# A change to a kernel

A Trainium2 kernel in Tile. Each change is traced through the code before it is run; then its result is given, and at the end why.

## The inputs

From the reference program:

~~~python
D_MODEL = 1024
BATCH = 1
SEQ = 512
DEPTH = 2
N_MIXERS = 2
MLA_HEADS = 8
MLA_Q_LORA = 256
MLA_KV_LORA = 256
MLA_NOPE = 128
MLA_ROPE = 64
MLA_V = 128
ROPE_THETA = 10000.0
Q_BLOCK = 128
HGRN_HEADS = 8
HGRN_DK = D_MODEL // HGRN_HEADS
HGRN_DV = D_MODEL // HGRN_HEADS
HGRN_CHUNK = 64
D_FF = ((8 * D_MODEL // 3 + 255) // 256) * 256
D_PLE = 256
LN_EPS = 1e-5
RMS_EPS = 1e-6
DEEPNORM_ALPHA = (2 * DEPTH) ** 0.25
DEEPNORM_BETA = (8 * DEPTH) ** -0.25
N_MLA_LAYERS = (DEPTH + N_MIXERS - 1) // N_MIXERS
N_HGRN_LAYERS = DEPTH // N_MIXERS
kernel_name = 'hybrid_mla_hgrn2_deepnorm_ple'
_drawn_inputs = setup_inputs
def setup_inputs(seed: int = 0) -> dict:
    key = jax.random.key(seed)
    ks = jax.random.split(key, 24)
    def w(k, shape, fan_in, scale=1.0):
        return jax.random.normal(k, shape, jnp.float32) * (fan_in ** -0.5) * scale
    def gain(k, shape):
        return 1.0 + 0.05 * jax.random.normal(k, shape, jnp.float32)
    def bias(k, shape):
        return 0.02 * jax.random.normal(k, shape, jnp.float32)
    NM, NH = N_MLA_LAYERS, N_HGRN_LAYERS
    return {
        'x': jax.random.normal(ks[0], (BATCH, SEQ, D_MODEL), jnp.float32),
        'p': jax.random.normal(ks[1], (DEPTH, BATCH, SEQ, D_PLE), jnp.float32),
        'positions': jnp.tile(jnp.arange(SEQ, dtype=jnp.int32)[None, :], (BATCH, 1)),
        'mla_w_dqkv': w(ks[2], (NM, D_MODEL, MLA_Q_LORA + MLA_KV_LORA + MLA_ROPE), D_MODEL),
        'mla_q_norm': gain(ks[3], (NM, MLA_Q_LORA)),
        'mla_kv_norm': gain(ks[4], (NM, MLA_KV_LORA)),
        'mla_w_uq': w(ks[5], (NM, MLA_Q_LORA, MLA_HEADS * (MLA_NOPE + MLA_ROPE)), MLA_Q_LORA),
        'mla_w_ukv': w(ks[6], (NM, MLA_KV_LORA, MLA_HEADS * (MLA_NOPE + MLA_V)), MLA_KV_LORA),
        'mla_w_o': w(ks[7], (NM, MLA_HEADS * MLA_V, D_MODEL), MLA_HEADS * MLA_V, DEEPNORM_BETA),
        'hgrn_w_in': w(ks[8], (NH, D_MODEL, 2 * HGRN_HEADS * HGRN_DK + 2 * HGRN_HEADS * HGRN_DV), D_MODEL),
        'hgrn_lb_logits': 0.1 * jax.random.normal(ks[9], (DEPTH, HGRN_HEADS * HGRN_DK), jnp.float32),
        'hgrn_out_norm': gain(ks[10], (NH, HGRN_HEADS * HGRN_DV)),
        'hgrn_w_o': w(ks[11], (NH, HGRN_HEADS * HGRN_DV, D_MODEL), HGRN_HEADS * HGRN_DV, DEEPNORM_BETA),
        'ffn_w_in': w(ks[12], (DEPTH, D_MODEL, 2 * D_FF), D_MODEL),
        'ffn_w_down': w(ks[13], (DEPTH, D_FF, D_MODEL), D_FF, DEEPNORM_BETA),
        'ln_mix_g': gain(ks[14], (DEPTH, D_MODEL)),
        'ln_mix_b': bias(ks[15], (DEPTH, D_MODEL)),
        'ln_ffn_g': gain(ks[16], (DEPTH, D_MODEL)),
        'ln_ffn_b': bias(ks[17], (DEPTH, D_MODEL)),
        'ple_w_proj': w(ks[18], (DEPTH, D_PLE, D_MODEL), D_PLE),
        'ple_w_gate': w(ks[19], (DEPTH, D_MODEL, D_MODEL), D_MODEL),
    }
def setup_inputs(seed=0):
    import zlib
    import numpy as np
    out = dict(_drawn_inputs(seed))
    spreads = {}
    factors = {'mla_q_norm': 8.0, 'mla_kv_norm': 8.0, 'hgrn_lb_logits': 8.0, 'hgrn_out_norm': 6.011}
    for name, (base, spread) in spreads.items():
        noise = np.random.default_rng([zlib.crc32(name.encode()), seed]).standard_normal(out[name].shape)
        drawn = base * np.exp(spread * noise) if base else spread * noise
        out[name] = __import__('jax').numpy.asarray(drawn.astype(out[name].dtype))
    for name, factor in factors.items():
        out[name] = (out[name] * factor).astype(out[name].dtype)
    return out
~~~

## The kernel

This version passes the check below. Parts that the changes do not touch are left out, as marked.

~~~python
import math
from contextlib import ExitStack
import numpy as np
import concourse.bacc as bacc
import concourse.bass as bass
import concourse.tile as tile
from concourse import mybir
from concourse._compat import with_exitstack
from concourse.bass_utils import run_bass_kernel_spmd
from concourse.masks import make_identity
F32 = mybir.dt.float32
F32R = mybir.dt.float32r
# ... lines 13 to 18 left out
P = 128
S = 512
D = 1024
NT = S // P
KC = D // P
DEPTH = 2
H = 8
NOPE = 128
ROPE = 64
HALF = ROPE // 2
DFF = 2816
NF = DFF // P
LN_EPS = 1e-5
RMS_EPS = 1e-6
ALPHA = (2 * DEPTH) ** 0.25
SM_SCALE = (NOPE + ROPE) ** -0.5
# ... lines 35 to 41 stand in the diff
    getcontext().prec = 60
    pi = Decimal("3.14159265358979323846264338327950288419716939937510582097494")
    t = (Decimal(2) ** e) / (2 * pi)
    t -= t.to_integral_value(rounding="ROUND_HALF_EVEN")
    out = []
    for bits in (12, 24, 36):
        w = (t * 2 ** bits).to_integral_value(rounding="ROUND_HALF_EVEN") / Decimal(2) ** bits
        out.append(float(w))
        t -= w
    return out
# ... lines 52 to 63 stand in the diff
        self.ps = pool("ps", bufs=4, space=bass.MemoryType.PSUM)
        self.n = 0
        self.pend = []
    def nm(self, s):
        self.n += 1
# ... lines 69 to 76 stand in the diff
        return self.sm.tile(shape, dt, tag=tag, bufs=bufs, name=self.nm(tag))
    def split(self, hi, lo, src, eng=None):
        self.nc.scalar.activation(hi, src, AF.Copy)
        (eng or self.nc.vector).tensor_tensor(out=lo, in0=src, in1=hi.bitcast(F32), op=ALU.subtract)
    def unit(self, src, pool=False):
        raw = self.wp.tile([P, 1024], F32, tag="raw", bufs=3, name=self.nm("raw"))
        self.nc.sync.dma_start(raw, src)
        hi = self.wp.tile([P, 1024], F32R, tag="whi", bufs=5, name=self.nm("whi"))
        lo = self.wp.tile([P, 1024], F32R, tag="wlo", bufs=5, name=self.nm("wlo"))
        self.split(hi, lo, raw, self.nc.gpsimd if pool else None)
        return hi, lo
    def mm3(self, ps, a, b, start, stop):
        mm = self.nc.tensor.matmul
        mm(ps, a[0], b[0], start=start, stop=False)
        mm(ps, a[0], b[1], start=False, stop=False)
        mm(ps, a[1], b[0], start=False, stop=stop)
    def rstd(self, src, mul, eps, n):
        nc = self.nc
        v = self.small([P, n], tag="rv")
        nc.vector.tensor_scalar(out=v, in0=src, scalar1=mul, scalar2=eps, op0=ALU.mult, op1=ALU.add)
        r = self.small([P, n], tag="rr")
        nc.gpsimd.tensor_tensor(out=r, in0=v, in1=self.mhalf[:, :n], op=ALU.pow)
        return r
    def consts(self):
        nc, cst = self.nc, self.cst
        warm = self.small([P, 1], tag="warm", bufs=1)
        nc.vector.memset(warm, 0.0)
        nc.scalar.activation(warm, warm, AF.Sin)
        self.mhalf = cst.tile([P, 8], F32, name="mhalf")
        nc.vector.memset(self.mhalf, -0.5)
        self.ident = cst.tile([P, P], F32, name="ident")
        make_identity(nc, self.ident)
        self.identb = cst.tile([P, P], BF16, name="identb")
        nc.vector.tensor_copy(self.identb, self.ident)
        self.cmask = cst.tile([P, P], BF16, name="cmask")
# ... lines 112 to 114 left out
        self.cmask_r = cst.tile([P, P], BF16, name="cmask_r")
# ... lines 116 to 118 left out
        self.lmask = cst.tile([P, NLEV, 2, P // 2], U8, name="lmask")
        self.lb = cst.tile([P, H], F32, name="lb")
# ... lines 121 to 131 left out
    def rope_tables(self, pos, invf):
        v = self.nc.vector
        W = [P, NT, HALF]
        cs = self.mid([P, 2, NT, HALF], tag="mb")
# ... lines 136 to 141 left out
        first = True
        for e in (20, 8, -4):
# ... lines 144 to 150 left out
            if first:
                v.tensor_copy(acc, prod)
            else:
                v.tensor_tensor(out=acc, in0=acc, in1=prod, op=ALU.add)
            first = False
            for w in c[1:]:
                v.scalar_tensor_tensor(out=acc, in0=pc, scalar=w, in1=acc, op0=ALU.mult, op1=ALU.add)
        v.scalar_tensor_tensor(out=acc, in0=rem, scalar=1.0 / (2 * math.pi), in1=acc, op0=ALU.mult, op1=ALU.add)
        lim = 0.49999997
        for dst, shift in ((self.cos, 0.25), (self.sin, 0.0)):
            v.tensor_scalar(out=prod, in0=acc, scalar1=shift, scalar2=None, op0=ALU.add)
            v.tensor_scalar(out=frac, in0=prod, scalar1=1.5 * 2.0 ** 23, scalar2=1.5 * 2.0 ** 23, op0=ALU.add, op1=ALU.subtract)
            v.tensor_tensor(out=prod, in0=prod, in1=frac, op=ALU.subtract)
            v.tensor_scalar(out=prod, in0=prod, scalar1=lim, scalar2=-lim, op0=ALU.min, op1=ALU.max)
            self.nc.scalar.activation(dst, prod, AF.Sin, scale=2 * math.pi)
    def lower_bounds(self, lg):
        v = self.nc.vector
        t = lambda tag: self.small([P, H], tag=tag, bufs=1)
        mx, e, s = t("lb_m"), self.small([P, DEPTH, H], tag="lb_e", bufs=1), t("lb_s")
        v.tensor_tensor(out=mx, in0=lg[:, 0], in1=lg[:, 1], op=ALU.max)
        v.tensor_tensor(out=e, in0=lg, in1=mx[:, None, :].broadcast_to([P, DEPTH, H]), op=ALU.subtract)
        self.nc.scalar.activation(e, e, AF.Exp)
        v.tensor_tensor(out=s, in0=e[:, 0], in1=e[:, 1], op=ALU.add)
        v.reciprocal(s, s)
        v.tensor_tensor(out=e, in0=e, in1=s[:, None, :].broadcast_to([P, DEPTH, H]), op=ALU.mult)
# ... lines 176 to 189 stand in the diff
        for args in self.pend:
# ... lines 191 to 221 stand in the diff
        for t in range(NT):
            n = 256 if t in cut else 512
            for c in range(0, 512, n):
                ps = self.bank()[:, :n]
# ... lines 226 to 274 stand in the diff
                self.mm3(acc[t][n], [z[:, t * P:(t + 1) * P] for z in h],
                         [z[:, n * 512:(n + 1) * 512] for z in w], k == 0, k == NF - 1)
        for k in range(NF - NL):
            w, h = self.unit(self.i["ffn_w_down"][l, k]), hsplit(k)
            for t in range(NT):
                part(k, t, h, w)
        last = [(k, self.unit(self.i["ffn_w_down"][l, k]), hsplit(k)) for k in range(NF - NL, NF)]
        for t in range(NT):
            for k, w, h in last:
                part(k, t, h, w)
            self.flush()
# ... lines 286 to 292 stand in the diff
        praw = self.mid([P, 2, S])
# ... lines 294 to 321 stand in the diff
        v = self.nc.vector
        tmp = self.mid([P, 4, int(np.prod(shape[1:]))])
        a, b, c, d = (tmp[:, k] for k in range(4))
        r = lambda z: z.rearrange("p (a b) -> p a b", b=HALF)
        v.tensor_tensor(out=r(a), in0=t1, in1=cos, op=ALU.mult)
        v.tensor_tensor(out=r(b), in0=t2, in1=sin, op=ALU.mult)
        v.tensor_tensor(out=r(c), in0=t2, in1=cos, op=ALU.mult)
        v.tensor_tensor(out=r(d), in0=t1, in1=sin, op=ALU.mult)
        self.nc.gpsimd.tensor_tensor(out=dst[:, :, 0, 0:HALF], in0=r(a), in1=r(b), op=ALU.subtract)
        self.nc.gpsimd.tensor_tensor(out=dst[:, :, 0, HALF:ROPE], in0=r(c), in1=r(d), op=ALU.add)
        self.nc.scalar.activation(dst[:, :, 1, :], dst[:, :, 0, :], AF.Copy)
    def mla(self):
# ... lines 334 to 353 stand in the diff
            if kc < KC - NL:
                for t in range(NT):
                    down(kc, t, w)
            if kc == 2:
# ... lines 358 to 371 stand in the diff
                nc.scalar.activation(junk[:, :256], dq[t][n][:, :256], AF.Square, accum_out=ss[:, n:n + 1])
            r = self.rstd(ss, 1.0 / 256, RMS_EPS, 2)
            cn = self.small([P, 512], tag="t2", bufs=T2)
            for n in range(2):
                sl = slice(n * 256, (n + 1) * 256)
                nc.vector.scalar_tensor_tensor(out=cn[:, sl], in0=dq[t][n][:, :256], scalar=r[:, n:n + 1], in1=gn[:, sl],
                                               op0=ALU.mult, op1=ALU.mult)
                nc.vector.tensor_copy(kr[:, t, n * HALF:(n + 1) * HALF], dq[t][n][:, 256:288])
# ... lines 380 to 387 stand in the diff
            ps = self.bank()
            for k in range(2):
                self.mm3(ps, [z[:, k, t * P:(t + 1) * P] for z in cq], [z[:, k * 512:(k + 1) * 512] for z in wr], k == 0, k == 1)
            qd = self.mid([P, H, 2, ROPE])
            pv = ps.rearrange("p (h r) -> p h r", r=ROPE)
            cb_ = self.cos[:, t][:, None, :].broadcast_to([P, H, HALF])
            sb_ = self.sin[:, t][:, None, :].broadcast_to([P, H, HALF])
            self.rotate(qd, pv[:, :, :HALF], pv[:, :, HALF:], cb_, sb_, [P, H, HALF])
            return qd
        def rope_qT(t, qd):
            for g in range(2):
                qp = self.bank("tp")
# ... lines 400 to 406 stand in the diff
            for n in range(2):
                ps = self.bank()
# ... lines 409 to 424 stand in the diff
                rope_qT(t - 1, qd[t - 1])
        kps = self.bank("tp")
# ... lines 427 to 433 stand in the diff
            if h % 2 == 0 and q == 0:
                wqk[h // 2] = [z.rearrange("p (h q k f) -> p h q k f", h=2, q=2, k=2) for z in self.unit(i["mla_w_qk"][h // 2])]
            ps = self.bank()
            for k in range(2):
                self.mm3(ps, [z[:, h % 2, q, k] for z in wqk[h // 2]], [z[:, k] for z in (cq, ckv)[q]], k == 0, k == 1)
            tt = self.mid([P, 2, S], F32R)
            self.split(tt[:, 0], tt[:, 1], ps)
            nope[h, q] = (tt[:, 0], tt[:, 1])
        def softmax(h, t):
            nk = (t + 1) * P
# ... lines 444 to 451 stand in the diff
            nc.vector.tensor_scalar(out=mx[:, 1:2], in0=mx[:, 0:1], scalar1=-SM_SCALE, scalar2=None, op0=ALU.mult)
            ex = self.small([P, 512], tag="t2", bufs=T2)
            nc.scalar.activation(ex[:, :nk], ps[:, :nk], AF.Exp, bias=mx[:, 1:2], scale=SM_SCALE, accum_out=mx[:, 2:3])
            nc.vector.reciprocal(mx[:, 3:4], mx[:, 2:3])
            nc.vector.tensor_scalar(out=ex[:, :nk], in0=ex[:, :nk], scalar1=mx[:, 3:4], scalar2=None, op0=ALU.mult)
            return ex
        def turn(h, t, ex):
            if t == 0:
                wa = [self.mid([P, NT, 2, P], F32R, 'mb') for _ in range(2)]
                wb = self.mid([P, 2, 2, 2, P], F32R, 'mb')
                wTs[h] = [wa, (wb[:, 0], wb[:, 1])]
            tp = self.bank("tp")
            for j in range(t + 1):
                nc.tensor.transpose(out=tp[:, j * P:(j + 1) * P], in_=ex[:, j * P:(j + 1) * P], identity=self.ident)
            for j in range(0, t + 1, 2):
                m = min(2, t + 1 - j)
                dst = [z[:, t - j, :m] for z in wTs[h][j // 2]]
                self.split(dst[0], dst[1], tp[:, j * P:(j + m) * P].rearrange("p (a b) -> p a b", b=P))
# ... lines 470 to 478 stand in the diff
        project(0, 1)
        rope_qT(NT - 1, qd[NT - 1])
        exs = {}
        for n in range(H * NT + LAG + 1):
            if n < H * NT:
                h, t = divmod(n, NT)
                exs[n] = softmax(h, t)
                if h + 1 < H and t < 2:
# ... lines 487 to 491 left out
            if 0 <= m < H * NT:
                turn(m // NT, m % NT, exs.pop(m))
        return oT
    def hgrn(self, xT):
# ... lines 496 to 512 stand in the diff
            f = z[:, :W2].rearrange("p (b x w) -> p b x w", x=2, w=w)
            r = z[:, W2:].rearrange("p (b x w) -> p b x w", x=2, w=w)
# ... lines 515 to 522 stand in the diff
                h = 2 * p + hh
                hd = lambda z: z.rearrange("p (r c t) -> p c r t", r=2, t=P)[:, 2 * hh:2 * hh + 2]
                tok = lambda z: z.rearrange("p (c r t) -> p c r t", r=2, t=P)
                pf = []
                for q in range(2):
# ... lines 528 to 534 stand in the diff
                a_.activation(hd(F), pf[0], AF.Sigmoid)
                a_.activation(hd(K), pf[0], AF.Sigmoid, scale=-1.0)
                a_.activation(tok(sg), pf[1], AF.Sigmoid)
                v_.tensor_scalar(out=hd(F), in0=hd(F), scalar1=oml, scalar2=lb, op0=ALU.mult, op1=ALU.add)
                v_.tensor_scalar(out=hd(K), in0=hd(K), scalar1=oml, scalar2=None, op0=ALU.mult)
                v_.tensor_tensor(out=hd(A), in0=pf[1], in1=tok(sg), op=ALU.mult)
                v_.tensor_tensor(out=hd(Q), in0=hd(A), in1=hd(F), op=ALU.mult)
            for r in range(2):
                hd = slice(r * W2, (r + 1) * W2)
                ps = self.bank("sc")
                for t in range(NT):
                    ts = slice(r * W2 + t * P, r * W2 + (t + 1) * P)
                    nc.tensor.matmul(ps[:, t * P:(t + 1) * P], K[:, ts], A[:, ts], start=True, stop=True)
                v_.tensor_tensor(out=A[:, hd].rearrange("p (t s) -> p t s", s=P), in0=ps.rearrange("p (t s) -> p t s", s=P),
                                 in1=self.ident[:, None, :].broadcast_to([P, NT, P]), op=ALU.mult)
            fl = self.mid([P, 2 * S], tag="mb")
            o = 0
            for lev in range(NLEV):
                w = 1 << lev
                nb = S // w
                X = self.small([P, 512], tag="t2", bufs=T2)
                a_.activation(pair_view(*(X.rearrange("p (b x w) -> p b x w", x=2, w=w)[:, :, x, :] for x in range(2))),
                              both(K, w, 0), AF.Copy)
                ps = self.bank("sc")
                for c in range(4):
                    cs = [z[:, c * P:(c + 1) * P].rearrange("p (b x w) -> p b x w", x=2, w=w) for z in (Q[:, :W2], Q[:, W2:])]
                    nc.tensor.matmul(ps[:, c * P:(c + 1) * P], X[:, c * P:(c + 1) * P],
                                     pair_view(cs[0][:, :, 1, :], cs[1][:, :, 0, :]), start=True, stop=True)
                F2 = [z.rearrange("p (b x) -> p b x", x=2) for z in (F[:, :nb], F[:, nb:2 * nb])]
                bc = [P, nb // 2, w]
                fac = [pair_view(F2[0][:, :, x:x + 1].broadcast_to(bc), F2[1][:, :, 1 - x:2 - x].broadcast_to(bc)) for x in range(2)]
                qv, kv = both(Q, w, 1), both(K, w, 0)
                v_.tensor_tensor(out=kv, in0=kv, in1=fac[1], op=ALU.mult)
                v_.tensor_tensor(out=qv, in0=qv, in1=fac[0], op=ALU.mult)
                v_.copy_predicated(out=both(A, w, 1), mask=self.lmask[:, lev][:, :, None, :].broadcast_to([P, 2, 4, 64]),
# ... lines 570 to 572 left out
                Fv = F[:, :2 * nb].rearrange("p (b x) -> p b x", x=2)
                nc.gpsimd.tensor_tensor(out=Fn, in0=Fv[:, :, 0], in1=Fv[:, :, 1], op=ALU.mult)
                F = Fn
            for hh in range(2):
                h = 2 * p + hh
                hs = slice(h * P, (h + 1) * P)
                tile_of = lambda z, t: z[:, col(hh, t):col(hh, t) + P]
                kp = self.bank("tp")
                for t in range(NT - 1):
                    nc.tensor.transpose(out=kp[:, t * P:(t + 1) * P], in_=tile_of(K, t), identity=self.ident)
                ks = self.mid([P, 2, NT - 1, P], tag="mb")
                kT, Sx = ks[:, 0], ks[:, 1]
# ... lines 585 to 591 stand in the diff
                    v_.scalar_tensor_tensor(out=Sx[:, t], in0=Sx[:, t - 1], scalar=F[:, c:c + 1],
                                            in1=up[:, t * P:(t + 1) * P], op0=ALU.mult, op1=ALU.add)
# ... lines 594 to 600 stand in the diff
                junk = self.small([P, D], BF16, tag="t2", bufs=T2)
                for t in range(NT):
# ... lines 603 to 630 stand in the diff
                wo = self.i["hgrn_w_o"]
            xT = self.out_proj(oT, wo, x, 2 * l)
            xT = self.ffn(l, x, xT, 2 * l + 1)
            xT = self.ple(l, x, xT, l == DEPTH - 1)
# ... lines 635 to 637 left out
def token_order():
    t = np.arange(S).reshape(NT, P)
    t[1::2] = t[1::2, ::-1]
    return t.reshape(-1)
def layouts(x, p, positions, mla_w_dqkv, mla_q_norm, mla_kv_norm, mla_w_uq, mla_w_ukv, mla_w_o,
            hgrn_w_in, hgrn_lb_logits, hgrn_out_norm, hgrn_w_o, ffn_w_in, ffn_w_down,
# ... lines 644 to 649 left out
    o["x"] = c(x.reshape(NT, P, D).transpose(1, 0, 2))
    o["xT"] = c(x.T.reshape(KC, P, S).transpose(1, 0, 2))
    o["p"] = c(p.transpose(0, 2, 1).reshape(DEPTH, 2, P, S).transpose(0, 2, 1, 3))
    o["positions"] = c(positions.reshape(NT, P).T)
    o["inv_freq"] = c(np.broadcast_to((10000.0 ** (-np.arange(0, ROPE, 2) / ROPE)).astype(np.float32), (P, HALF)))
    o["lb_logits"] = c(a(hgrn_lb_logits).reshape(DEPTH, H, P).transpose(2, 0, 1))
    o["mla_norm"] = c(np.broadcast_to(np.concatenate([a(mla_q_norm)[0], a(mla_kv_norm)[0]]), (P, 512)))
    o["hgrn_out_norm"] = c(np.broadcast_to(a(hgrn_out_norm)[0], (P, D)))
    ln = []
# ... lines 659 to 663 left out
    for lev in range(NLEV):
        w = 1 << lev
        t = np.arange(P).reshape(-1, 2, w)
        lo, up = t[:, 0].reshape(1, -1), t[:, 1].reshape(1, -1)
# ... lines 668 to 671 left out
    o["mla_w_dqkv"] = c(np.concatenate([w[:, :256], w[:, 512:544], w[:, 256:512], w[:, 544:]], 1).reshape(KC, P, 576))
    uq = a(mla_w_uq)[0].reshape(2, P, H, NOPE + ROPE)
    ukv = a(mla_w_ukv)[0].reshape(2, P, H, 2, NOPE)
    qk = np.stack([uq[..., :NOPE], ukv[:, :, :, 0]])
    o["mla_w_qk"] = c(qk.reshape(2, 2, P, H // 2, 2, P).transpose(3, 2, 4, 0, 1, 5).reshape(H // 2, P, 1024))
    o["mla_w_qr"] = c(uq[..., NOPE:].transpose(1, 0, 2, 3).reshape(P, 1024))
    def halves(w):
        n = w.shape[0] // 256
        return w.reshape(n, 2, P, 2, 512).transpose(3, 0, 2, 1, 4).reshape(2, n, P, 1024)
    def blocks(w):
        n = w.shape[1] // P
        return w.reshape(KC, P, n, P).transpose(2, 1, 0, 3).reshape(n, P, 1024)
    o["mla_w_v"] = c(halves(ukv[:, :, :, 1].reshape(256, D))[:, 0])
    o["mla_w_o"] = c(halves(a(mla_w_o)[0]))
    w = a(hgrn_w_in)[0]
    o["hgrn_w_fq"] = c(np.stack([blocks(w[:, D:2 * D]), blocks(w[:, :D])], 1))
    o["hgrn_w_v"] = c(halves(w[:, 2 * D:3 * D]))
    o["hgrn_w_g"] = c(halves(w[:, 3 * D:]))
    o["hgrn_w_o"] = c(halves(a(hgrn_w_o)[0]))
    w = a(ffn_w_in)
    o["ffn_w_in"] = c(np.stack([np.stack([blocks(w[l][:, :DFF]), blocks(w[l][:, DFF:])], 1) for l in range(DEPTH)]))
    o["ffn_w_down"] = c(a(ffn_w_down).reshape(DEPTH, NF, P, D))
    o["ple_w_proj"] = c(np.stack([halves(a(ple_w_proj)[l])[:, 0] for l in range(DEPTH)]))
# ... lines 695 to 701 stand in the diff
    with tile.TileContext(nc) as tc:
        trunk(tc, ins, out)
    r = run_bass_kernel_spmd(nc, [arrays], core_ids=[0])
    y = r.results[0]["out"].transpose(1, 0, 2).reshape(S, D)
    return np.ascontiguousarray(y[np.argsort(token_order())])[None]
~~~

## The check

Each version is built for the chip and then run in the instruction-level simulator with its race detector on. The run must end, and the outputs must be finite and agree with the reference within bounds. A version can fail by a data race, a semaphore race, a deadlock, NaN or inf, wrong values, a read of memory that it has not written, or a refusal by the build. The simulator fills memory that was never written with NaN and refuses most reads of bytes that still belong to an earlier tile. Tile gives a tile its slot at its first write; tiles of one tag take their slots in the order in which the code first writes them, while other ready work may be reordered; a deadlock over slots is found when the kernel is built.

## Change 1, to the kernel above

~~~diff
--- before.py
+++ after.py
@@ -35,7 +35,8 @@
 NLEV = 7
 NEG = -1e30
 T2 = 4
-MID_BUFS = {"ma": 4, "mb": 5}
+MID_BUFS = {"ma": 5, "mb": 5}
+SLOTS = 14
 PSUM_BUFS = {"ps": 3, "sc": 2, "tp": 2, "wg": 1}
 def _turn_words(e):
     from decimal import Decimal, getcontext
@@ -52,12 +53,62 @@
 def pair_view(u, v):
     assert u.ap == v.ap
     return bass.AP(u.tensor, u.offset, [u.ap[0], (v.offset - u.offset, 2), *u.ap[1:]])
+class Rows:
+    def __init__(self, b, dt=F32):
+        self.z = [b.slot([P, 2, D], dt) for _ in range(NT // 2)]
+    def __call__(self, t, cols=slice(None)):
+        return self.z[t // 2][:, t % 2, cols]
+class Pair:
+    def __init__(self, b):
+        self.b = b
+        self.z = [[b.slot([P, 4, S], F32R) for _ in range(2)] for _ in range(KC // 4)]
+    def __call__(self, kc, cols=slice(None)):
+        return [z[:, kc % 4, cols] for z in self.z[kc // 4]]
+    def sink(self, t, n, ps):
+        hi, lo = (z[:, :, t * P:(t + 1) * P] for z in self.z[n])
+        self.b.split(hi, lo, ps)
+class Winograd:
+    def __init__(self, b):
+        self.b = b
+        two = lambda: [b.slot([P, 2, 4, 256], F32R) for _ in range(2)]
+        self.a1, self.s13, self.s24 = two(), two(), two()
+        self.a22 = b.slot([P, 2, 4, 256], F32R)
+        self.raw = [b.mid([P, 4, 256]) for _ in range(2)]
+        self.at = {}
+    def __call__(self, name):
+        if name == "A22":
+            return self.a22[:, 0], self.a22[:, 1]
+        z, n = {"A11": (self.a1, 0), "A12": (self.a1, 1), "S1": (self.s13, 0), "S3": (self.s13, 1),
+                "S2": (self.s24, 0), "S4": (self.s24, 1)}[name]
+        return z[0][:, n], z[1][:, n]
+    def sink(self, t, n, ps):
+        b, nc = self.b, self.b.nc
+        cs = slice(t % 2 * P, t % 2 * P + P)
+        if t < 2:
+            b.split(self.a1[0][:, n, :, cs], self.a1[1][:, n, :, cs], ps)
+            nc.scalar.activation(self.raw[n][:, :, cs], ps, AF.Copy)
+            return
+        if n == 0:
+            a21 = b.small([P, 4, P], tag="t2", bufs=T2)
+            nc.scalar.activation(a21, ps, AF.Copy)
+            sx = b.mid([P, 2, 4, P], tag="mb")
+            nc.vector.tensor_tensor(out=sx[:, 1], in0=self.raw[0][:, :, cs], in1=ps, op=ALU.subtract)
+            self.at[t] = a21, sx
+            return
+        a21, sx = self.at.pop(t)
+        sy = b.mid([P, 2, 4, P], tag="mb")
+        nc.vector.tensor_tensor(out=sx[:, 0], in0=ps, in1=a21, op=ALU.add)
+        nc.vector.tensor_tensor(out=sy[:, 0], in0=ps, in1=sx[:, 1], op=ALU.subtract)
+        b.split(self.a22[:, 0, :, cs], self.a22[:, 1, :, cs], ps)
+        nc.gpsimd.tensor_tensor(out=sy[:, 1], in0=self.raw[1][:, :, cs], in1=sy[:, 0], op=ALU.subtract)
+        b.split(self.s13[0][:, :, :, cs], self.s13[1][:, :, :, cs], sx)
+        b.split(self.s24[0][:, :, :, cs], self.s24[1][:, :, :, cs], sy)
 class Builder:
     def __init__(self, ctx, tc, ins, out):
         self.tc, self.nc, self.i, self.out = tc, tc.nc, ins, out
         pool = lambda name, **kw: ctx.enter_context(tc.tile_pool(name=name, **kw))
         self.cst = pool("cst", bufs=1)
-        self.big = pool("big", bufs=6)
+        self.big = pool("big", bufs=SLOTS)
         self.wp = pool("wp", bufs=5)
         self.t4 = pool("t4", bufs=4)
         self.sm = pool("sm", bufs=4)
@@ -69,8 +120,8 @@
         return f"{s}_{self.n}"
     def bank(self, tag="ps"):
         return self.ps.tile([P, 512], F32, tag=tag, bufs=PSUM_BUFS[tag], name=self.nm(tag))
-    def bigt(self, shape, dt=F32):
-        return self.big.tile(shape, dt, tag="big", name=self.nm("big"))
+    def slot(self, shape, dt=F32):
+        return self.big.tile(shape, dt, tag="big", bufs=SLOTS, name=self.nm("big"))
     def mid(self, shape, dt=F32, tag="ma"):
         return self.t4.tile(shape, dt, tag=tag, bufs=MID_BUFS[tag], name=self.nm(tag))
     def small(self, shape, dt=F32, tag="sm", bufs=4):
@@ -176,14 +227,11 @@
         v.tensor_tensor(out=s, in0=e[:, 0], in1=e[:, 1], op=ALU.add)
         v.tensor_tensor(out=self.lb, in0=s, in1=e[:, 0], op=ALU.subtract)
         v.tensor_scalar(out=self.oml, in0=self.lb, scalar1=-1.0, scalar2=1.0, op0=ALU.mult, op1=ALU.add)
-    def to_feat(self, src, dst, t, c0, n):
-        for g in range(0, n, 4):
-            m = min(4, n - g)
-            ps = self.bank("tp")
-            for c in range(m):
-                self.nc.tensor.transpose(out=ps[:, c * P:(c + 1) * P], in_=src[:, (g + c) * P:(g + c + 1) * P], identity=self.ident)
-            sl = (slice(None), slice(c0 + g, c0 + g + m), slice(t * P, (t + 1) * P))
-            self.split(dst[0][sl], dst[1][sl], ps.rearrange("p (c t) -> p c t", t=P)[:, :m])
+    def to_feat(self, src, sink, t, n):
+        ps = self.bank("tp")
+        for c in range(4):
+            self.nc.tensor.transpose(out=ps[:, c * P:(c + 1) * P], in_=src[:, c * P:(c + 1) * P], identity=self.ident)
+        sink(t, n, ps.rearrange("p (c t) -> p c t", t=P))
     def defer(self, *args):
         self.pend.append(args)
     def flush(self):
@@ -191,31 +239,30 @@
             self.to_feat(*args)
         self.pend = []
     def ln_params(self, idx):
-        g = self.cst.tile([P, D], F32, tag="ln_g", bufs=1, name=self.nm("lng"))
-        b = self.cst.tile([P, D], F32, tag="ln_b", bufs=1, name=self.nm("lnb"))
-        self.nc.sync.dma_start(g, self.i["ln"][2 * idx])
-        self.nc.sync.dma_start(b, self.i["ln"][2 * idx + 1])
-        return g, b
+        gb = self.slot([P, 2, D])
+        for n in range(2):
+            self.nc.sync.dma_start(gb[:, n], self.i["ln"][2 * idx + n])
+        return gb[:, 0], gb[:, 1]
     def ln_half(self, x, t, n, ps, st):
-        xs = x[:, t, n * 512:(n + 1) * 512]
+        xs = x(t, slice(n * 512, (n + 1) * 512))
         self.nc.vector.scalar_tensor_tensor(out=xs, in0=xs, scalar=ALPHA, in1=ps, op0=ALU.mult, op1=ALU.add,
                                             accum_out=st[:, n:n + 1])
-    def ln_finish(self, x, t, st, gb, xT):
+    def ln_finish(self, x, t, st, gb, sink):
         nc, v = self.nc, self.nc.vector
         junk = self.small([P, D], BF16, tag="t2", bufs=T2)
         v.tensor_tensor(out=st[:, 2:3], in0=st[:, 0:1], in1=st[:, 1:2], op=ALU.add)
         v.tensor_scalar(out=st[:, 2:3], in0=st[:, 2:3], scalar1=-1.0 / D, scalar2=None, op0=ALU.mult)
-        nc.scalar.activation(junk, x[:, t], AF.Square, bias=st[:, 2:3], accum_out=st[:, 3:4])
+        nc.scalar.activation(junk, x(t), AF.Square, bias=st[:, 2:3], accum_out=st[:, 3:4])
         r = self.rstd(st[:, 3:4], 1.0 / D, LN_EPS, 1)
         for n in range(2):
             sl = slice(n * 512, (n + 1) * 512)
-            xs = x[:, t, sl]
+            xs = x(t, sl)
             v.scalar_tensor_tensor(out=xs, in0=xs, scalar=st[:, 2:3], in1=gb[0][:, sl], op0=ALU.add, op1=ALU.mult)
         for n in range(2):
             sl = slice(n * 512, (n + 1) * 512)
-            xs = x[:, t, sl]
+            xs = x(t, sl)
             v.scalar_tensor_tensor(out=xs, in0=xs, scalar=r, in1=gb[1][:, sl], op0=ALU.mult, op1=ALU.add)
-            self.defer(xs, xT, t, 4 * n, 4)
+            self.defer(xs, sink, t, n)
     def new_stats(self):
         return self.small([P, 4], tag="lnst", bufs=6)
     def rows(self, lhs, units, consume, cut=()):
@@ -226,49 +273,116 @@
                 for u, w in enumerate(units):
                     for k in range(2):
                         kc = 2 * u + k
-                        a = [z[:, kc, t * P:(t + 1) * P] for z in lhs]
+                        a = lhs(kc, slice(t * P, (t + 1) * P))
                         b = [z[:, k * 512 + c:k * 512 + c + n] for z in w]
                         self.mm3(ps, a, b, kc == 0, kc == KC - 1)
                 self.flush()
                 consume(t, slice(c, c + n), ps)
     def out_proj(self, lhs, src, x, ln):
-        xT = self.pair()
+        xT = Winograd(self)
         gb = self.ln_params(ln)
         st = [self.new_stats() for _ in range(NT)]
         self.rows(lhs, [self.unit(src[0, u]) for u in range(4)], lambda t, c, ps: self.ln_half(x, t, 0, ps, st[t]))
         def fin(t, c, ps):
             self.ln_half(x, t, 1, ps, st[t])
-            self.ln_finish(x, t, st[t], gb, xT)
+            self.ln_finish(x, t, st[t], gb, xT.sink)
         self.rows(lhs, [self.unit(src[1, u], u % 2 == 0) for u in range(4)], fin)
         return xT
+    def gate_up(self, l, xT):
+        nc, v = self.nc, self.nc.vector
+        win = self.i["ffn_w_in"][l]
+        hT = []
+        N = 256
+        def prep(j):
+            ra, rb = (self.wp.tile([P, 1024], F32, tag="raw", bufs=3, name=self.nm("raw")) for _ in range(2))
+            nc.sync.dma_start(ra, win[j, 0])
+            nc.sync.dma_start(rb, win[j, 1])
+            wt = lambda tag: self.wp.tile([P, 1024], F32R, tag=tag, bufs=5, name=self.nm(tag))
+            h1, l1 = wt("whi"), wt("wlo")
+            self.split(h1, l1, ra)
+            ta, tb = self.mid([P, 1024]), self.mid([P, 1024])
+            lo, up = slice(0, 512), slice(512, 1024)
+            nc.gpsimd.tensor_tensor(out=ta[:, up], in0=rb[:, up], in1=rb[:, lo], op=ALU.subtract)
+            nc.gpsimd.tensor_tensor(out=ta[:, lo], in0=rb[:, lo], in1=ra[:, lo], op=ALU.subtract)
+            v.tensor_tensor(out=tb[:, lo], in0=ta[:, up], in1=ra[:, lo], op=ALU.add)
+            v.tensor_tensor(out=tb[:, up], in0=tb[:, lo], in1=ra[:, up], op=ALU.subtract)
+            b22 = self.mid([P, 2, 512], F32R)
+            self.split(b22[:, 0], b22[:, 1], rb[:, up])
+            h2, l2 = wt("whi"), wt("wlo")
+            self.split(h2, l2, ta)
+            h3, l3 = self.mid([P, 1024], F32R, "mb"), self.mid([P, 1024], F32R, "mb")
+            self.split(h3, l3, tb)
+            return {"B11": (h1[:, lo], l1[:, lo]), "B21": (h1[:, up], l1[:, up]), "B22": (b22[:, 0], b22[:, 1]),
+                    "T1": (h2[:, lo], l2[:, lo]), "T3": (h2[:, up], l2[:, up]),
+                    "T2": (h3[:, lo], l3[:, lo]), "T4": (h3[:, up], l3[:, up])}
+        def product(ps, s, t, start, stop):
+            for kc in range(4):
+                self.mm3(ps[:, :N], [z[:, kc * P:(kc + 1) * P] for z in t], [z[:, kc] for z in s],
+                         start and kc == 0, stop and kc == 3)
+        def block(j):
+            w = prep(j)
+            if j < 20 and j % 4 == 0:
+                hT.append(self.slot([P, 4, S]))
+            elif j == 20:
+                hT.append(self.mid([P, 2, S]))
+            h = hT[j // 4][:, j % 4]
+            two = lambda: self.small([P, 2, N], tag="t2", bufs=T2)
+            A, B = self.bank(), self.bank("sc")
+            c, g = two(), two()
+            product(A, xT("A11"), w["B11"], True, False)
+            nc.scalar.activation(c[:, 0], A[:, :N], AF.Copy)
+            def p2():
+                product(B, xT("A12"), w["B21"], True, True)
+                v.tensor_tensor(out=g[:, 0], in0=B[:, :N], in1=c[:, 0], op=ALU.add)
+                nc.scalar.activation(g[:, 0], g[:, 0], AF.Silu)
+            def p4():
+                Dp = self.bank("wg")
+                product(Dp, xT("A22"), w["T4"], True, True)
+                d = two()
+                nc.scalar.activation(d[:, 0], Dp[:, :N], AF.Copy)
+                return d
+            if j < 2:
+                p2()
+                self.flush()
+                yield
+                d = p4()
+                yield
+            C = self.bank()
+            e = two()
+            product(C, xT("S1"), w["T1"], True, False)
+            nc.scalar.activation(e[:, 0], C[:, :N], AF.Copy)
+            if j >= 2:
+                p2()
+            product(A, xT("S2"), w["T2"], False, False)
+            nc.scalar.activation(c[:, 1], A[:, :N], AF.Copy)
+            if j >= 2:
+                d = p4()
+            product(C, xT("S4"), w["B22"], False, True)
+            v.tensor_tensor(out=e[:, 1], in0=C[:, :N], in1=c[:, 1], op=ALU.add)
+            nc.gpsimd.tensor_tensor(out=h[:, :N], in0=e[:, 1], in1=g[:, 0], op=ALU.mult)
+            product(A, xT("S3"), w["T3"], False, True)
+            v.tensor_tensor(out=g[:, 1], in0=A[:, :N], in1=d[:, 0], op=ALU.subtract)
+            v.tensor_tensor(out=d[:, 1], in0=A[:, :N], in1=e[:, 0], op=ALU.add)
+            nc.scalar.activation(g[:, 1], g[:, 1], AF.Silu)
+            nc.gpsimd.tensor_tensor(out=h[:, N:], in0=d[:, 1], in1=g[:, 1], op=ALU.mult)
+            yield
+        first = [block(0), block(1)]
+        for _ in range(3):
+            for b in first:
+                next(b)
+        for j in range(2, NF):
+            for _ in block(j):
+                pass
+        return hT
     def ffn(self, l, x, xT, ln):
-        nc = self.nc
-        hT = [self.bigt([P, 8, S]), self.bigt([P, 8, S]), self.bigt([P, 6, S])]
-        NB = 2
-        def block(j, w, lo, n):
-            ps = [self.bank(), self.bank()]
-            for q in range(2):
-                for kc in range(KC):
-                    self.mm3(ps[q][:, :n], [z[:, kc * P:(kc + 1) * P] for z in w[q]],
-                             [z[:, kc, lo:lo + n] for z in xT], kc == 0, kc == KC - 1)
-            g = self.small([P, 512], tag="t2", bufs=T2)
-            nc.scalar.activation(g[:, :n], ps[0][:, :n], AF.Silu)
-            nc.vector.tensor_tensor(out=hT[j // 8][:, j % 8, lo:lo + n], in0=ps[1][:, :n], in1=g[:, :n], op=ALU.mult)
-        win = self.i["ffn_w_in"][l]
-        ws = [[self.unit(win[j, q], True) for q in range(2)] for j in range(NB)]
-        for lo in (0, 256):
-            for j in range(NB):
-                block(j, ws[j], lo, 256)
-                self.flush()
-        for j in range(NB, NF):
-            block(j, [self.unit(win[j, q]) for q in range(2)], 0, 512)
+        hT = self.gate_up(l, xT)
         gb = self.ln_params(ln)
-        yT = self.pair()
+        yT = Pair(self)
         acc = [(self.bank(f), self.bank(g)) for f, g in (("tp", "tp"), ("sc", "sc"), ("ps", "ps"), ("ps", "wg"))]
         NL = 3
         def hsplit(k):
             h = self.mid([P, 2, S], F32R)
-            self.split(h[:, 0], h[:, 1], hT[k // 8][:, k % 8, :])
+            self.split(h[:, 0], h[:, 1], hT[k // 4][:, k % 4, :])
             return h[:, 0], h[:, 1]
         def part(k, t, h, w):
             for n in range(2):
@@ -286,7 +400,7 @@
             st = self.new_stats()
             for n in range(2):
                 self.ln_half(x, t, n, acc[t][n], st)
-            self.ln_finish(x, t, st, gb, yT)
+            self.ln_finish(x, t, st, gb, yT.sink)
         return yT
     def ple(self, l, x, xT, last):
         nc = self.nc
@@ -294,28 +408,28 @@
         nc.sync.dma_start(praw, self.i["p"][l])
         pT = (self.mid([P, 2, S], F32R), self.mid([P, 2, S], F32R))
         self.split(pT[0], pT[1], praw)
-        pp = self.bigt([P, NT, D])
-        yT = None if last else self.pair()
+        pp = Rows(self)
+        yT = None if last else Pair(self)
         for n in range(2):
             w = self.unit(self.i["ple_w_proj"][l, n])
             for t in range(NT):
                 ps = self.bank()
                 for k in range(2):
                     self.mm3(ps, [z[:, k, t * P:(t + 1) * P] for z in pT], [z[:, k * 512:(k + 1) * 512] for z in w], k == 0, k == 1)
-                nc.scalar.activation(pp[:, t, n * 512:(n + 1) * 512], ps, AF.Copy)
+                nc.scalar.activation(pp(t, slice(n * 512, (n + 1) * 512)), ps, AF.Copy)
         self.flush()
         for n in range(2):
             def fin(t, c, ps):
                 sg = self.small([P, 512], tag="t2", bufs=T2)[:, c]
                 c = slice(n * 512 + c.start, n * 512 + c.stop)
                 nc.scalar.activation(sg, ps, AF.Sigmoid)
-                xs = x[:, t, c]
-                nc.vector.tensor_tensor(out=sg, in0=sg, in1=pp[:, t, c], op=ALU.mult)
+                xs = x(t, c)
+                nc.vector.tensor_tensor(out=sg, in0=sg, in1=pp(t, c), op=ALU.mult)
                 nc.vector.tensor_tensor(out=xs, in0=xs, in1=sg, op=ALU.add)
                 if yT is None:
                     nc.sync.dma_start(self.out[:, t, c], xs)
                 else:
-                    self.defer(xs, yT, t, 4 * n, 4)
+                    self.defer(xs, yT.sink, t, n)
             self.rows(xT, [self.unit(self.i["ple_w_gate"][l, n, u]) for u in range(4)], fin, (NT - 1,) if last and n else ())
         return yT
     def rotate(self, dst, t1, t2, cos, sin, shape):
@@ -334,20 +448,21 @@
         nc = self.nc
         i = self.i
         gn = self.mid([P, 512])
-        xr = self.bigt([P, KC, S])
-        xT = (self.bigt([P, KC, S], F32R), self.bigt([P, KC, S], F32R))
+        xr = [self.slot([P, 4, S]) for _ in range(2)]
+        xT = Pair(self)
         dq = [(self.bank(f), self.bank(g)) for f, g in (("tp", "tp"), ("sc", "sc"), ("ps", "ps"), ("ps", "wg"))]
         def down(kc, t, w):
             for n in range(2):
-                self.mm3(dq[t][n][:, :288], [z[:, kc, t * P:(t + 1) * P] for z in xT],
+                self.mm3(dq[t][n][:, :288], xT(kc, slice(t * P, (t + 1) * P)),
                          [z[:, n * 288:(n + 1) * 288] for z in w], kc == 0, kc == KC - 1)
         NL = 3
         ws = []
         for kc in range(KC):
-            nc.sync.dma_start(xr[:, kc], i["xT"][:, kc])
+            xk = xr[kc // 4][:, kc % 4]
+            nc.sync.dma_start(xk, i["xT"][:, kc])
             raw = self.wp.tile([P, 576], F32, tag="raw", bufs=3, name=self.nm("raw"))
             nc.sync.dma_start(raw, i["mla_w_dqkv"][kc])
-            self.split(xT[0][:, kc], xT[1][:, kc], xr[:, kc])
+            self.split(*xT(kc), xk)
             w = [self.wp.tile([P, 576], F32R, tag=g, bufs=5, name=self.nm(g)) for g in ("whi", "wlo")]
             self.split(w[0], w[1], raw)
             ws.append(w)
@@ -358,14 +473,14 @@
                 self.load_small()
                 nc.sync.dma_start(gn, i["mla_norm"])
         kr = self.mid([P, NT, ROPE])
-        cb = self.bigt([P, 2, 4, S], F32R)
-        cT = (cb[:, 0], cb[:, 1])
+        cT = [self.slot([P, 4, S], F32R) for _ in range(2)]
+        csink = lambda t, n, ps: self.split(*(z[:, :, t * P:(t + 1) * P] for z in cT), ps)
         cns = []
         for t in range(NT):
             for kc in range(KC - NL, KC):
                 down(kc, t, ws[kc])
             if t >= 2:
-                self.to_feat(cns[t - 2], cT, t - 2, 0, 4)
+                self.to_feat(cns[t - 2], csink, t - 2, 0)
             ss = self.small([P, 2], tag="ss")
             junk = self.small([P, D], BF16, tag="t2", bufs=T2)
             for n in range(2):
@@ -380,8 +495,8 @@
             cns.append(cn)
         cq = [z[:, 0:2] for z in cT]
         ckv = [z[:, 2:4] for z in cT]
-        qs = self.bigt([P, H, S], F32R)
-        vt = (self.bigt([P, NT, D], F32R), self.bigt([P, NT, D], F32R))
+        qs = [self.slot([P, 4, S], F32R) for _ in range(2)]
+        vt = (Rows(self, F32R), Rows(self, F32R))
         wr = self.unit(i["mla_w_qr"])
         wv = [self.unit(i["mla_w_v"][n]) for n in range(2)]
         def rope_q(t):
@@ -400,7 +515,7 @@
                 for h in range(4):
                     nc.tensor.transpose(out=qp[:, h * P:(h + 1) * P], in_=qd[:, 4 * g + h].rearrange("p a b -> p (a b)"), identity=self.ident)
                 q3 = qp.rearrange("p (h t) -> p h t", t=P)
-                dst = qs[:, 4 * g:4 * g + 4, t * P:(t + 1) * P]
+                dst = qs[g][:, :, t * P:(t + 1) * P]
                 nc.scalar.activation(dst, q3, AF.Copy)
                 nc.vector.tensor_tensor(out=dst[64:], in0=q3[64:], in1=dst[64:].bitcast(F32), op=ALU.subtract)
         def values(t):
@@ -409,16 +524,16 @@
                 for k in range(2):
                     self.mm3(ps, [z[:, k, t * P:(t + 1) * P] for z in ckv], [z[:, k * 512:(k + 1) * 512] for z in wv[n]], k == 0, k == 1)
                 sl = slice(n * 512, (n + 1) * 512)
-                self.split(vt[0][:, t, sl], vt[1][:, t, sl], ps)
+                self.split(vt[0](t, sl), vt[1](t, sl), ps)
         krd = self.mid([P, NT, 2, ROPE])
-        k1 = self.small([P, S], F32R, tag="k1", bufs=1)
-        k2 = self.small([P, S], F32R, tag="k2", bufs=1)
+        kk = self.slot([P, 2, S], F32R)
+        k1, k2 = kk[:, 0], kk[:, 1]
         qd = {}
         for t in range(NT):
             qd[t] = rope_q(t)
             values(t)
             if t < 2:
-                self.to_feat(cns[t + 2], cT, t + 2, 0, 4)
+                self.to_feat(cns[t + 2], csink, t + 2, 0)
             if t == 1:
                 self.rotate(krd, kr[:, :, :HALF], kr[:, :, HALF:], self.cos, self.sin, [P, NT, HALF])
             if t:
@@ -427,7 +542,7 @@
         for t in range(NT):
             nc.tensor.transpose(out=kps[:, t * P:(t + 1) * P], in_=krd[:, t].rearrange("p a b -> p (a b)"), identity=self.ident)
         self.split(k1, k2, kps)
-        oT = self.pair()
+        oT = Pair(self)
         nope = {}
         wqk = {}
         def project(h, q):
@@ -444,8 +559,8 @@
             ts = slice(t * P, (t + 1) * P)
             ps = self.bank("sc")
             self.mm3(ps[:, :nk], [z[:, ts] for z in nope[h, 0]], [z[:, :nk] for z in nope[h, 1]], True, False)
-            nc.tensor.matmul(ps[:, :nk], qs[:, h, ts], k1[:, :nk], start=False, stop=False)
-            nc.tensor.matmul(ps[:, :nk], qs[:, h, ts], k2[:, :nk], start=False, stop=False)
+            nc.tensor.matmul(ps[:, :nk], qs[h // 4][:, h % 4, ts], k1[:, :nk], start=False, stop=False)
+            nc.tensor.matmul(ps[:, :nk], qs[h // 4][:, h % 4, ts], k2[:, :nk], start=False, stop=False)
             nc.tensor.matmul(ps[:, ts], self.identb, (self.cmask, self.cmask_r)[t % 2], start=False, stop=True)
             mx = self.small([P, 4], tag="mx")
             nc.vector.tensor_reduce(out=mx[:, 0:1], in_=ps[:, :nk], op=ALU.max, axis=AX.X)
@@ -470,9 +585,9 @@
         def weigh(h):
             ps = self.bank("wg")
             for j in range(NT):
-                self.mm3(ps[:, j * P:], [z[:, j, h * P:(h + 1) * P] for z in vt],
+                self.mm3(ps[:, j * P:], [z(j, slice(h * P, (h + 1) * P)) for z in vt],
                          [z[:, j % 2:, j % 2] for z in wTs[h][j // 2]], j == 0, j == NT - 1)
-            self.split(oT[0][:, h], oT[1][:, h], ps)
+            self.split(*oT(h), ps)
         wTs = {}
         LAG = 3
         project(0, 0)
@@ -496,17 +611,17 @@
         nc = self.nc
         v_, a_ = nc.vector, nc.scalar
         i = self.i
-        onorm = self.cst.tile([P, D], F32, tag="ln_g", bufs=1, name="onorm")
+        onorm = self.slot([P, D])
         nc.sync.dma_start(onorm, i["hgrn_out_norm"])
         lm = self.mid([P, NLEV, 2, P // 2], I32)
         nc.sync.dma_start(lm, i["lmask"])
         nc.gpsimd.tensor_copy(self.lmask, lm)
-        vv = self.bigt([P, NT, D])
+        vv = Rows(self)
         for n in range(2):
             def fin(t, c, ps):
-                a_.activation(vv[:, t, n * 512:(n + 1) * 512], ps, AF.Copy)
+                a_.activation(vv(t, slice(n * 512, (n + 1) * 512)), ps, AF.Copy)
             self.rows(xT, [self.unit(i["hgrn_w_v"][n, u]) for u in range(4)], fin)
-        on = self.bigt([P, NT, D])
+        on = Rows(self)
         W2 = 4 * P
         col = lambda hh, t: (t % 2) * W2 + (2 * hh + t // 2) * P
         def both(z, w, up):
@@ -515,8 +630,8 @@
             return pair_view(f[:, :, up, :], r[:, :, 1 - up, :])
         for p in range(H // 2):
             if p % 2 == 0:
-                bt = self.bigt([P, 4, 2 * S])
-                Q, K, A, F = (bt[:, c] for c in range(4))
+                bt = [self.slot([P, 2, 2 * S]) for _ in range(2)]
+                Q, K, A, F = (z[:, c] for z in bt for c in range(2))
             else:
                 Q, K, A, F = (self.mid([P, 2 * S]) for _ in range(4))
             for hh in range(2):
@@ -528,7 +643,7 @@
                     w = self.unit(i["hgrn_w_fq"][h, q])
                     ps = self.bank()
                     for kc in range(KC):
-                        self.mm3(ps, [z[:, kc * P:(kc + 1) * P] for z in w], [z[:, kc] for z in xT], kc == 0, kc == KC - 1)
+                        self.mm3(ps, [z[:, kc * P:(kc + 1) * P] for z in w], xT(kc), kc == 0, kc == KC - 1)
                     pf.append(tok(ps))
                 lb, oml = self.lb[:, h:h + 1], self.oml[:, h:h + 1]
                 sg = self.small([P, 512], tag="t2", bufs=T2)
@@ -585,7 +700,7 @@
                 a_.activation(kT.rearrange("p a b -> p (a b)"), kp[:, :(NT - 1) * P], AF.Copy)
                 up = self.bank("tp")
                 for t in range(NT - 1):
-                    nc.tensor.matmul(up[:, t * P:(t + 1) * P], kT[:, t], vv[:, t, hs], start=True, stop=True)
+                    nc.tensor.matmul(up[:, t * P:(t + 1) * P], kT[:, t], vv(t, hs), start=True, stop=True)
                 v_.tensor_copy(Sx[:, 0], up[:, :P])
                 for t in range(1, NT - 1):
                     c = col(hh, t) // P
@@ -594,7 +709,7 @@
                 op = self.bank("wg")
                 for t in range(NT):
                     ts = slice(t * P, (t + 1) * P)
-                    nc.tensor.matmul(op[:, ts], tile_of(A, t), vv[:, t, hs], start=True, stop=t == 0)
+                    nc.tensor.matmul(op[:, ts], tile_of(A, t), vv(t, hs), start=True, stop=t == 0)
                     if t:
                         nc.tensor.matmul(op[:, ts], tile_of(Q, t), Sx[:, t - 1], start=False, stop=True)
                 ss = self.small([P, NT], tag="oss")
@@ -603,28 +718,27 @@
                     a_.activation(junk[:, :P], op[:, t * P:(t + 1) * P], AF.Square, accum_out=ss[:, t:t + 1])
                 r = self.rstd(ss, 1.0 / P, RMS_EPS, NT)
                 for t in range(NT):
-                    v_.scalar_tensor_tensor(out=on[:, t, hs], in0=op[:, t * P:(t + 1) * P], scalar=r[:, t:t + 1],
+                    v_.scalar_tensor_tensor(out=on(t, hs), in0=op[:, t * P:(t + 1) * P], scalar=r[:, t:t + 1],
                                             in1=onorm[:, hs], op0=ALU.mult, op1=ALU.mult)
-        oT = self.pair()
+        oT = Pair(self)
         for n in range(2):
             def fin(t, c, ps):
                 sg = self.small([P, 512], tag="t2", bufs=T2)
                 a_.activation(sg, ps, AF.Silu)
-                os_ = on[:, t, n * 512:(n + 1) * 512]
+                os_ = on(t, slice(n * 512, (n + 1) * 512))
                 v_.tensor_tensor(out=os_, in0=os_, in1=sg, op=ALU.mult)
-                self.defer(os_, oT, t, 4 * n, 4)
+                self.defer(os_, oT.sink, t, n)
             self.rows(xT, [self.unit(i["hgrn_w_g"][n, u]) for u in range(4)], fin)
         return oT
-    def pair(self):
-        return self.bigt([P, KC, S], F32R), self.bigt([P, KC, S], F32R)
     def build(self):
         self.consts()
         x = xT = None
         for l in range(DEPTH):
             if l == 0:
                 oT = self.mla()
-                x = self.bigt([P, NT, D])
-                self.nc.sync.dma_start(x, self.i["x"])
+                x = Rows(self)
+                for n in range(2):
+                    self.nc.sync.dma_start(x.z[n], self.i["x"][:, 2 * n:2 * n + 2])
                 wo = self.i["mla_w_o"]
             else:
                 oT = self.hgrn(xT)
@@ -695,7 +809,7 @@
     o["ple_w_gate"] = c(np.stack([halves(a(ple_w_gate)[l]) for l in range(DEPTH)]))
     return o
 def kernel(**inputs):
-    nc = bacc.Bacc("TRN2", target_bir_lowering=False, num_devices=1)
+    nc = bacc.Bacc("TRN2", target_bir_lowering=False, num_devices=1, dynamic_dma_scratch_size=1024)
     arrays = layouts(**inputs)
     ins = {k: nc.dram_tensor(k, v.shape, mybir.dt.from_np(v.dtype), kind="ExternalInput").ap() for k, v in arrays.items()}
     out = nc.dram_tensor("out", (P, NT, D), F32, kind="ExternalOutput").ap()
~~~

### Trace

**Step 1. Hunks in order.**
- Constants: `ma` goes 4→5, `SLOTS = 14` is new, `T2 = 4` and `PSUM_BUFS` stay unchanged context.
- `Rows`, `Pair`, `Winograd`: tensors are cut into `big` slots; the Winograd sink also uses `ma` (`raw`), `t2` (`a21`) and `mb` (`sx`, `sy`).
- `slot` replaces `bigt`; `to_feat` takes a sink and does one group of four transposes in a `tp` bank.
- `ln_params` takes one slot in place of two const tiles; the LN helpers index x by call.
- `gate_up`: Strassen-Winograd products replace the direct gate and up products; tags `big`, `raw`, `whi`, `wlo`, `ma`, `mb`, `t2`; PSUM `ps`, `sc`, `wg`, and `tp` in the flush.
- `ffn`: hT comes in groups of four row blocks.
- `ple`, `mla`, `hgrn`, `build`: re-indexing onto the new classes; `kk` replaces `k1`/`k2`.
- `kernel`: `dynamic_dma_scratch_size=1024`.

**Step 2. Space.** Each slot, [P,4,512], [P,2,1024] or [P,2,4,256] in fp32, is 8192 bytes. So `big` is 114688, `ma` 20480, `mb` 20480, `wp` (3+5+5)×4096 = 53248, and `t2` 8192: 217088 bytes. Visible constants and small tags add roughly 4300, for about 221400. The Trainium skill's SBUF page gives 224 KiB active and 16 KiB of descriptor scratch. Taking the new argument as scratch of 1024 leaves 228352, nearly 7 KiB to spare. PSUM stays 3+2+2+1 = 8 banks. No refusal is found here on the printed lines.

**Step 3. Slots of `big`.** At the start of `mla`: xr 2, xT 4, cT 2, qs 2, vt 4, kk 1. xr is last read by the splits that fill xT, and xT by the down projections, whose results cT needs, so the later tiles can take their places. Later cT 2 + qs 2 + vt 4 + kk 1 + oT 4 = 13; x comes after these and waits only for earlier readers. In `out_proj`: oT 4 + x 2 + gb 1 + Winograd (2+2+2+1 = 7) = 14, exactly `SLOTS`. oT is read only by `rows`, which does not need hT, so hT's first slot comes free. This count closes at 14.

**Step 4. Winograd sink arithmetic.** For t ≥ 2, n = 0: `sx[:, 1]` = A11−A21 = S3. For n = 1: `sx[:, 0]` = A22+A21 = S1, `sy[:, 0]` = A22−S3 = S2, `sy[:, 1]` = A12−S2 = S4. The name table matches. `raw` columns for t = 2, 3 are 0:128 and 128:256, written at t = 0, 1. The GpSimd subtract reads `raw` and `sy`, both SBUF, and each VectorE op has at most one PSUM input.

**Step 5. Weight side and products.** `ta[:, up]` = B22−B12 = T3, `ta[:, lo]` = B12−B11 = T1, `tb[:, lo]` = T3+B11 = T2, `tb[:, up]` = T2−B21 = T4. Bank A holds P1, then P1+P6, then adds P7; C holds P5, then P5+P3. The outputs are gate P1+P2, up C+(P1+P6), second gate A−P4, second up A+P5. All four agree with the algorithm. The copies read an open group between matmuls; the PSUM page says that hardware allows a synchronised read of a partial sum mid-group.

**Step 6. `ma`, `mb` and PSUM in the first two blocks.** `raw` ×2 plus `ta`, `tb`, `b22` of block 0 is 5 of 5 `ma`. `self.flush()` in block 0 ends the use of `raw` before prep(1) writes. Block 0's `b22` plus three of block 1 is 4. `mb`: block 0's `h3`, `l3` plus `sx`, `sy` of t = 3 is 4 of 5; then two pairs make 4. PSUM: A0, A1, C0 fill `ps`; B0, B1 fill `sc`; D0 and D1 take turns in `wg`, but each leaves only through its copy into a `t2` tile.

**Step 7. `t2`: how many are live?** `two = lambda: self.small([P, 2, N], tag="t2", bufs=T2)` gives four slots. A single block uses c, g, d, e: four, all live together at `e[:, 1]`. That fits for j ≥ 2. The first two blocks, however, run interleaved:
`for _ in range(3): for b in first: next(b)`.
- Trip 0, block 0: `c[:, 0]` is written (c0), then `g[:, 0]` in `p2()` (g0). Live: 2. The flush brings in `a21` for t = 3, whose last reader is the n = 1 sink of the same flush. Back to 2.
- Trip 0, block 1: c1, g1. Live: 4 of 4. Its flush finds `pend` empty.
- Trip 1, block 0: `p4()` creates `d = two()` and writes `nc.scalar.activation(d[:, 0], Dp[:, :N], AF.Copy)`. This is a fifth tile.

**Step 8. Can one of the four be free by then?** c0 is written again by `nc.scalar.activation(c[:, 1], A[:, :N], AF.Copy)` and last read by `v.tensor_tensor(out=e[:, 1], in0=C[:, :N], in1=c[:, 1], ...)`, both in trip 2. That read writes e0, itself a `t2` tile first written after d0 and d1. g0 is last read by `h[:, N:]`, after `g[:, 1]`, which reads d0. c1 and g1 have the same uses in block 1's trip 2. A slot is released only after all of a tile's accessors, whole tile and not half. So every holder waits on an instruction that needs d0 or e0, and d0 waits on a holder.

**Step 9. Could reordering save it?** First writes within a tag keep code order: c0, g0, a21, c1, g1, d0, d1, e0. Even if other ready work moves, e0 cannot precede d0. Older `t2` tiles (LN `junk`, earlier `a21`) can all finish; their release does not change the four held. Seven tiles (c, g, d twice, plus e0) would have to coexist in four slots. The cycle is certain.

**Step 10. Remaining places, briefly.** hT groups: j // 4 gives 0 to 5, with the sixth [P,2,S] from `ma` holding j = 20, 21; `hsplit` indexes the same way. hgrn `bt` yields Q, K from the first slot and A, F from the second, all [P,1024]. `both` and `pair_view` join halves within one view, so the split does not cross tiles. `kk` is written by `self.split(k1, k2, kps)` before any softmax.

**Step 11. Weighing.** The algebra and the 14-slot count hold, and the space sum leaves room. The single fault found is the `t2` cycle in the first FFN: d0's first write waits for a slot that only later uses of c0, g0, c1 or g1 can release. It does not depend on the schedule, and should be found when the kernel is built. The forecast is a deadlock.

Verdict before the run: it deadlocks (chance of passing: 4 in 100).

### Result

The version deadlocked.

~~~text
DeadlockException: Deadlock detected!
Tile wg_439_2272 (needed by I-2273, InstMatmult from kernel.py::141) is waiting for a slot of tag 'wg' of pool 'ps' (bufs=1); all of that tag's slots are held by wg_437_2257.
Tile ps_443_2345 (needed by I-2347, InstMatmult from kernel.py::141) is waiting for a slot of tag 'ps' of pool 'ps' (bufs=3); all of that tag's slots are held by ps_413_2146, ps_433_2226, ps_441_2287.
Tile t2_438_2270 (needed by I-2271, InstActivation from kernel.py::342) is waiting for a slot of tag 't2' of pool 'sm' (bufs=4); all of that tag's slots are held by t2_415_2148, t2_416_2149, t2_435_2228, t2_436_2229.
Tile whi_485_2665 (needed by I-2667, InstActivation from kernel.py::130) is waiting for a slot of tag 'whi' of pool 'wp' (bufs=5); all of that tag's slots are held by whi_429_2218, whi_447_2407, whi_452_2420, whi_466_2536, whi_471_2549.
Tile mb_474_2554 (needed by I-2556, InstTensorTensor from kernel.py::131) is waiting for a slot of tag 'mb' of pool 't4' (bufs=5); all of that tag's slots are held by mb_431_2222, mb_432_2223, mb_454_2424, mb_455_2425, mb_473_2553.
Tile ma_487_2669 (needed by I-2671, InstTensorTensor from kernel.py::305) is waiting for a slot of tag 'ma' of pool 't4' (bufs=5); all of that tag's slots are held by ma_407_2134, ma_428_2215, ma_451_2417, ma_469_2541, ma_470_2546.
Tile raw_504_2792 (needed by I-2794, InstDMACopy from kernel.py::299) is waiting for a slot of tag 'raw' of pool 'wp' (bufs=3); all of that tag's slots are held by raw_483_2661, raw_484_2662, raw_503_2791.
If the tiles on a line above must be live at the same time, raise bufs= for their tag or give some of them another tag.
  line 816, in kernel: with tile.TileContext(nc) as tc:
~~~

## Why change 1 failed

Another version passed the same check. Against the failing version (the hunks that bear on the fault; 2 others are left out):

~~~diff
--- before.py
+++ after.py
@@ -326,45 +326,46 @@
             elif j == 20:
                 hT.append(self.mid([P, 2, S]))
             h = hT[j // 4][:, j % 4]
-            two = lambda: self.small([P, 2, N], tag="t2", bufs=T2)
+            part = lambda: self.small([P, N], tag="part", bufs=7)
+            copy = lambda dst, src: nc.scalar.activation(dst, src[:, :N], AF.Copy)
             A, B = self.bank(), self.bank("sc")
-            c, g = two(), two()
-            product(A, xT("A11"), w["B11"], True, False)
-            nc.scalar.activation(c[:, 0], A[:, :N], AF.Copy)
+            g0 = part()
+            product(A, xT("A11"), w["B11"])
+            copy(g0, A)
             def p2():
-                product(B, xT("A12"), w["B21"], True, True)
-                v.tensor_tensor(out=g[:, 0], in0=B[:, :N], in1=c[:, 0], op=ALU.add)
-                nc.scalar.activation(g[:, 0], g[:, 0], AF.Silu)
+                product(B, xT("A12"), w["B21"])
+                v.tensor_tensor(out=g0, in0=B[:, :N], in1=g0, op=ALU.add)
+                nc.scalar.activation(g0, g0, AF.Silu)
             def p4():
-                Dp = self.bank("wg")
-                product(Dp, xT("A22"), w["T4"], True, True)
-                d = two()
-                nc.scalar.activation(d[:, 0], Dp[:, :N], AF.Copy)
-                return d
+                d = self.bank("wg")
+                product(d, xT("A22"), w["T4"])
+                g1 = part()
+                copy(g1, d)
+                return g1
             if j < 2:
                 p2()
                 self.flush()
                 yield
-                d = p4()
+                g1 = p4()
                 yield
             C = self.bank()
-            e = two()
-            product(C, xT("S1"), w["T1"], True, False)
-            nc.scalar.activation(e[:, 0], C[:, :N], AF.Copy)
+            u0, u1 = part(), part()
+            product(C, xT("S1"), w["T1"])
+            copy(u1, C)
             if j >= 2:
                 p2()
-            product(A, xT("S2"), w["T2"], False, False)
-            nc.scalar.activation(c[:, 1], A[:, :N], AF.Copy)
+            product(A, xT("S2"), w["T2"], True)
+            copy(u0, A)
             if j >= 2:
-                d = p4()
-            product(C, xT("S4"), w["B22"], False, True)
-            v.tensor_tensor(out=e[:, 1], in0=C[:, :N], in1=c[:, 1], op=ALU.add)
-            nc.gpsimd.tensor_tensor(out=h[:, :N], in0=e[:, 1], in1=g[:, 0], op=ALU.mult)
-            product(A, xT("S3"), w["T3"], False, True)
-            v.tensor_tensor(out=g[:, 1], in0=A[:, :N], in1=d[:, 0], op=ALU.subtract)
-            v.tensor_tensor(out=d[:, 1], in0=A[:, :N], in1=e[:, 0], op=ALU.add)
-            nc.scalar.activation(g[:, 1], g[:, 1], AF.Silu)
-            nc.gpsimd.tensor_tensor(out=h[:, N:], in0=d[:, 1], in1=g[:, 1], op=ALU.mult)
+                g1 = p4()
+            product(C, xT("S4"), w["B22"], True)
+            v.tensor_tensor(out=u0, in0=C[:, :N], in1=u0, op=ALU.add)
+            nc.gpsimd.tensor_tensor(out=h[:, :N], in0=u0, in1=g0, op=ALU.mult)
+            product(A, xT("S3"), w["T3"], True)
+            v.tensor_tensor(out=g1, in0=A[:, :N], in1=g1, op=ALU.subtract)
+            v.tensor_tensor(out=u1, in0=A[:, :N], in1=u1, op=ALU.add)
+            nc.scalar.activation(g1, g1, AF.Silu)
+            nc.gpsimd.tensor_tensor(out=h[:, N:], in0=u1, in1=g1, op=ALU.mult)
             yield
         first = [block(0), block(1)]
         for _ in range(3):
~~~

Rule, as the message states it: a tile waits while other tiles hold every slot of its tag. `two` takes `t2` tiles with `bufs=T2`, which is 4. `for b in first: next(b)` interleaves two blocks. Trip 0 writes `c, g` of both: `t2_415`, `t2_416`, `t2_435`, `t2_436` likely are these, filling the tag. In trip 1 block 0's `d` (likely `t2_438`) needs a fifth slot for its copy out of `wg`. The holders are still to be used in trip 2: `c[:, 1]` is read into `e[:, 1]`, and `e` is first written after both `d` tiles; `g[:, 1]` is computed from `d[:, 0]`. No holder can end before `d` gets a slot.

The other lines follow: `wg_437` cannot be copied out, so `wg_439` waits, and the `ps`, weight and `raw` queues back up behind.

The repair's printed hunk replaces `c, g, d, e` with `part` tiles, `bufs=7`. The P1 copy goes into `g0`, so block 0 in trip 2 needs g0 and g1 of both blocks plus `u0`, `u1`: six. That cures the cycle. Before change 1 the two early blocks allocated one `t2` tile `g` per `block` call, used up within that call.

On a chip. The build stops while the instructions are being ordered, so no program exists and nothing reaches a chip.

The trace in hindsight. Steps 7 and 8 decided it; the four holders in the message match step 7.

Step 8 is false in "every holder waits on an instruction that needs d0 or e0": c1 and g1 need e1 and d1, which stand behind d0 in the tag's order. The cycle remains.

Step 2's "roughly 4300" was not summed line by line. The passing version adds 7 × 1024 = 7168 bytes, giving 217088 + 7168 = 224256 and leaving 4096 under 228352, so 4300 is too high if that limit holds.

The passing version settles Winograd arithmetic and slot counts for the simulator. It also calls `product` with other arguments, and the new body of `product` is not printed; whether the failing version's open groups would have passed was not run.

To carry over. When a block is turned into generators that run interleaved, count each tag's tiles that stay live across the yields over all blocks together, and compare with `bufs` at the first write that exceeds it.
